# Quarter-wise output store, filler matmuls on the PE between stages, and an earlier zeroing of the expert scatter operands

A Trainium2 kernel in raw Bass, reviewed for correctness before it was run.

## The reference

~~~python
import jax, jax.numpy as jnp
from jax import lax
import numpy as np
D_MODEL = 1024
BATCH = 1
SEQ = 256
DEPTH = 2
N_MEM = 256
RET_HEADS = 4
RET_HEAD_DIM = 128
RET_WIDTH = RET_HEADS * RET_HEAD_DIM
RET_CHUNK = 128
CONV_CH = 512
CONV_WIDTH = 31
XATTN_HEADS = 4
XATTN_HEAD_DIM = 128
XATTN_WIDTH = XATTN_HEADS * XATTN_HEAD_DIM
N_EXPERTS = 16
N_GROUPS = 4
EXPERTS_PER_GROUP = N_EXPERTS // N_GROUPS
TOP_K = 2
D_EXPERT = 512
ROPE_BASE = 10000.0
EPS = 1e-6
IN_COLS = 4 * RET_WIDTH + 2 * CONV_CH + 2 * D_MODEL
kernel_name = 'hybrid_retention_conformer_xattn_grouped_moe'
def _rmsnorm(x, g):
    xf = x.astype(jnp.float32)
    y = xf * lax.rsqrt(jnp.mean(xf * xf, axis=-1, keepdims=True) + EPS)
    return (y * g.astype(jnp.float32)).astype(x.dtype)
def _rotary(t, positions):
    half = t.shape[-1] // 2
    inv_freq = ROPE_BASE ** (-jnp.arange(half, dtype=jnp.float32) / half)
    ang = positions.astype(jnp.float32)[:, None] * inv_freq[None, :]
    cos = jnp.cos(ang)[None, :, None, :]
    sin = jnp.sin(ang)[None, :, None, :]
    tf = t.astype(jnp.float32)
    t1, t2 = tf[..., :half], tf[..., half:]
    return jnp.concatenate([t1 * cos - t2 * sin, t2 * cos + t1 * sin], axis=-1).astype(t.dtype)
def _retention(q, k, v):
    b, s, h, dh = q.shape
    c = RET_CHUNK
    n = s // c
    log_gamma = jnp.log(1.0 - 2.0 ** (-5.0 - jnp.arange(h, dtype=jnp.float32)))
    qf = q.astype(jnp.float32).reshape(b, n, c, h, dh)
    kf = k.astype(jnp.float32).reshape(b, n, c, h, dh) * (dh ** -0.5)
    vf = v.astype(jnp.float32).reshape(b, n, c, h, dh)
    idx = jnp.arange(c, dtype=jnp.float32)
    diff = idx[:, None] - idx[None, :]
    decay = jnp.where(diff[None] >= 0.0,
                      jnp.exp(jnp.maximum(diff, 0.0)[None] * log_gamma[:, None, None]), 0.0)
    scores = jnp.einsum('bnihd,bnjhd->bnhij', qf, kf) * decay[None, None]
    inner = jnp.einsum('bnhij,bnjhe->bnihe', scores, vf)
    zeta = jnp.exp((c - 1.0 - idx)[None, :] * log_gamma[:, None])
    kv = jnp.einsum('bnjhd,hj,bnjhe->nbhde', kf, zeta, vf)
    chunk_decay = jnp.exp(c * log_gamma)[None, :, None, None]
    def step(state, kv_n):
        return chunk_decay * state + kv_n, state
    _, prev = lax.scan(step, jnp.zeros((b, h, dh, dh), jnp.float32), kv)
    xi = jnp.exp((idx + 1.0)[None, :] * log_gamma[:, None])
    cross = jnp.einsum('bnihd,nbhde,hi->bnihe', qf, prev, xi)
    return (inner + cross).reshape(b, s, h, dh)
def _conv_module(u, conv_w, conv_b, ln_g, ln_b, w_proj):
    a, g = jnp.split(u, 2, axis=-1)
    z = a * jax.nn.sigmoid(g)
    z = jnp.pad(z, ((0, 0), (CONV_WIDTH - 1, 0), (0, 0)))
    z = lax.conv_general_dilated(z, conv_w[:, None, :], window_strides=(1,), padding='VALID',
                                 dimension_numbers=('NWC', 'WIO', 'NWC'),
                                 feature_group_count=CONV_CH) + conv_b
    zf = z.astype(jnp.float32)
    mu = jnp.mean(zf, axis=-1, keepdims=True)
    var = jnp.mean(jnp.square(zf - mu), axis=-1, keepdims=True)
    zf = (zf - mu) * lax.rsqrt(var + EPS) * ln_g.astype(jnp.float32) + ln_b.astype(jnp.float32)
    z = jax.nn.silu(zf).astype(u.dtype)
    return z @ w_proj
def _cross_attention(h, mem_n, w_xq, w_xkv, w_xo):
    b, s, _ = h.shape
    m = mem_n.shape[1]
    q = (h @ w_xq).reshape(b, s, XATTN_HEADS, XATTN_HEAD_DIM)
    kv = (mem_n @ w_xkv).reshape(b, m, 2, XATTN_HEADS, XATTN_HEAD_DIM)
    k, v = kv[:, :, 0], kv[:, :, 1]
    sc = jnp.einsum('bshd,bmhd->bhsm', q.astype(jnp.float32), k.astype(jnp.float32)) * (XATTN_HEAD_DIM ** -0.5)
    p = jax.nn.softmax(sc, axis=-1)
    o = jnp.einsum('bhsm,bmhd->bshd', p, v.astype(jnp.float32)).astype(h.dtype)
    return o.reshape(b, s, XATTN_WIDTH) @ w_xo
def _grouped_moe(h, w_router, b_router, w_gate, w_up, w_down):
    b, s, d = h.shape
    t = h.reshape(b * s, d)
    scores = jax.nn.sigmoid(t.astype(jnp.float32) @ w_router.astype(jnp.float32))
    sel = scores + b_router.astype(jnp.float32)
    grp = sel.reshape(-1, N_GROUPS, EXPERTS_PER_GROUP)
    grp_score = jnp.sum(lax.top_k(grp, TOP_K)[0], axis=-1)
    best_group = jnp.argmax(grp_score, axis=-1)
    in_group = (jnp.arange(N_EXPERTS) // EXPERTS_PER_GROUP)[None, :] == best_group[:, None]
    _, e_idx = lax.top_k(jnp.where(in_group, sel, -jnp.inf), TOP_K)
    w_sel = jnp.take_along_axis(scores, e_idx, axis=-1)
    w_sel = w_sel / jnp.sum(w_sel, axis=-1, keepdims=True)
    gates = jnp.sum(jax.nn.one_hot(e_idx, N_EXPERTS, dtype=jnp.float32) * w_sel[..., None], axis=1)
    y = jnp.zeros((b * s, d), jnp.float32)
    for e in range(N_EXPERTS):
        he = jax.nn.silu(t @ w_gate[e]) * (t @ w_up[e])
        y = y + gates[:, e:e + 1] * (he @ w_down[e]).astype(jnp.float32)
    return y.astype(h.dtype).reshape(b, s, d)
def setup_inputs(seed: int = 0) -> dict:
    key = jax.random.key(seed)
    ks = jax.random.split(key, 32)
    f32 = jnp.float32
    def nrm(k, shape, fan_in, scale=1.0):
        return jax.random.normal(k, shape, f32) * (scale * fan_in ** -0.5)
    def gain(k, shape):
        return 1.0 + 0.05 * jax.random.normal(k, shape, f32)
    return {
        'x': jax.random.normal(ks[0], (BATCH, SEQ, D_MODEL), f32),
        'mem': jax.random.normal(ks[1], (BATCH, N_MEM, D_MODEL), f32),
        'positions': jnp.arange(SEQ, dtype=jnp.int32),
        'norm_mix_g': gain(ks[2], (DEPTH, D_MODEL)),
        'w_in': nrm(ks[3], (DEPTH, D_MODEL, IN_COLS), D_MODEL),
        'b_branch_gate': 0.02 * jax.random.normal(ks[4], (DEPTH, 2 * D_MODEL), f32),
        'ret_norm_g': gain(ks[5], (DEPTH, RET_WIDTH)),
        'w_ret_out': nrm(ks[6], (DEPTH, RET_WIDTH, D_MODEL), RET_WIDTH),
        'conv_w': nrm(ks[7], (DEPTH, CONV_WIDTH, CONV_CH), CONV_WIDTH),
        'conv_b': 0.02 * jax.random.normal(ks[8], (DEPTH, CONV_CH), f32),
        'conv_ln_g': gain(ks[9], (DEPTH, CONV_CH)),
        'conv_ln_b': 0.02 * jax.random.normal(ks[10], (DEPTH, CONV_CH), f32),
        'w_conv_out': nrm(ks[11], (DEPTH, CONV_CH, D_MODEL), CONV_CH),
        'w_mix_out': nrm(ks[12], (DEPTH, D_MODEL, D_MODEL), D_MODEL, 0.5),
        'norm_xattn_g': gain(ks[13], (DEPTH, D_MODEL)),
        'norm_mem_g': gain(ks[14], (DEPTH, D_MODEL)),
        'w_xq': nrm(ks[15], (DEPTH, D_MODEL, XATTN_WIDTH), D_MODEL),
        'w_xkv': nrm(ks[16], (DEPTH, D_MODEL, 2 * XATTN_WIDTH), D_MODEL),
        'w_xo': nrm(ks[17], (DEPTH, XATTN_WIDTH, D_MODEL), XATTN_WIDTH, 0.5),
        'norm_ffn_g': gain(ks[18], (DEPTH, D_MODEL)),
        'w_router': nrm(ks[19], (D_MODEL, N_EXPERTS), D_MODEL),
        'b_router': 0.01 * jax.random.normal(ks[20], (N_EXPERTS,), f32),
        'w_exp_gate': nrm(ks[21], (DEPTH, N_EXPERTS, D_MODEL, D_EXPERT), D_MODEL),
        'w_exp_up': nrm(ks[22], (DEPTH, N_EXPERTS, D_MODEL, D_EXPERT), D_MODEL),
        'w_exp_down': nrm(ks[23], (DEPTH, N_EXPERTS, D_EXPERT, D_MODEL), D_EXPERT, 0.5),
        'norm_final_g': gain(ks[24], (D_MODEL,)),
    }
def reference(x, mem, positions, norm_mix_g, w_in, b_branch_gate, ret_norm_g, w_ret_out,
              conv_w, conv_b, conv_ln_g, conv_ln_b, w_conv_out, w_mix_out,
              norm_xattn_g, norm_mem_g, w_xq, w_xkv, w_xo, norm_ffn_g,
              w_router, b_router, w_exp_gate, w_exp_up, w_exp_down, norm_final_g):
    b, s, _ = x.shape
    o_q, o_k, o_v, o_g = RET_WIDTH, 2 * RET_WIDTH, 3 * RET_WIDTH, 4 * RET_WIDTH
    o_c = o_g + 2 * CONV_CH
    for l in range(DEPTH):
        h = _rmsnorm(x, norm_mix_g[l])
        u = h @ w_in[l]
        q = _rotary(u[..., :o_q].reshape(b, s, RET_HEADS, RET_HEAD_DIM), positions)
        k = _rotary(u[..., o_q:o_k].reshape(b, s, RET_HEADS, RET_HEAD_DIM), positions)
        v = u[..., o_k:o_v].reshape(b, s, RET_HEADS, RET_HEAD_DIM)
        r = _retention(q, k, v)
        r = r * lax.rsqrt(jnp.mean(r * r, axis=-1, keepdims=True) + EPS)
        r = r.reshape(b, s, RET_WIDTH) * ret_norm_g[l].astype(jnp.float32)
        r = (jax.nn.silu(u[..., o_v:o_g].astype(jnp.float32)) * r).astype(x.dtype)
        y_ret = r @ w_ret_out[l]
        y_conv = _conv_module(u[..., o_g:o_c], conv_w[l], conv_b[l], conv_ln_g[l], conv_ln_b[l],
                              w_conv_out[l])
        gate = jax.nn.sigmoid(u[..., o_c:] + b_branch_gate[l])
        g_ret, g_conv = gate[..., :D_MODEL], gate[..., D_MODEL:]
        x = x + (g_ret * y_ret + g_conv * y_conv) @ w_mix_out[l]
        x = x + _cross_attention(_rmsnorm(x, norm_xattn_g[l]), _rmsnorm(mem, norm_mem_g[l]),
                                 w_xq[l], w_xkv[l], w_xo[l])
        x = x + _grouped_moe(_rmsnorm(x, norm_ffn_g[l]), w_router, b_router,
                             w_exp_gate[l], w_exp_up[l], w_exp_down[l])
    return _rmsnorm(x, norm_final_g)
_drawn_inputs = setup_inputs
def setup_inputs(seed=0):
    import zlib
    import numpy as np
    out = dict(_drawn_inputs(seed))
    spreads = {}
    factors = {'b_branch_gate': 3.062, 'conv_ln_b': 3.038, 'norm_mem_g': 2.825}
    for name, (base, spread) in spreads.items():
        noise = np.random.default_rng([zlib.crc32(name.encode()), seed]).standard_normal(out[name].shape)
        drawn = base * np.exp(spread * noise) if base else spread * noise
        out[name] = __import__('jax').numpy.asarray(drawn.astype(out[name].dtype))
    for name, factor in factors.items():
        out[name] = (out[name] * factor).astype(out[name].dtype)
    return out
~~~

## The kernel before

This version passed the check below.

Parts that the change does not touch are left out, as marked.

~~~python
from contextlib import ExitStack
import numpy as np
import concourse.bass as bass
from concourse import mybir
P = 128
D = 1024
S = 256
KD = D // P
TB = S // P
HEADS = 4
CB = 4
TAPS = 31
ZW = S + TAPS - 1
E = 16
SLOTS = 64
PAIRS = E // 2
CHUNK = 2048
RAW = 4
SPLIT = 4
DENSE = 36
PAIR = 12
AHEAD = SPLIT
EPS = 1e-6
SCALE = float(P) ** -0.5
BIG = 1e30
TWO_PI = 2.0 * np.pi
PI_A = 6.28125
PI_B = float(np.float32(np.floor((TWO_PI - PI_A) * 2.0 ** 20) / 2.0 ** 20))
PI_C = float(TWO_PI - PI_A - PI_B)
MAGIC = 12582912.0
C_ID, C_ONE, C_SWAP, C_BEFORE = 0, 128, 256, 384
C_BAND = 512
C_IOTA = C_BAND + 7 * 32
C_KEY4 = C_IOTA + (S // SLOTS + 1) * P
C_KEY16 = C_KEY4 + 4
C_EPS = C_KEY16 + 16
C_BOTH = C_EPS + 1
C_DECAY = C_BOTH + SLOTS
C_ALL = C_DECAY + HEADS * S
V_MIX, V_XATTN, V_MEM, V_FFN = 0, 8, 16, 24
V_BG = 32
V_RET = 48
V_CB, V_LG, V_LB = 52, 56, 60
V_TAP = 64
V_ALL = V_TAP + TAPS * CB
G_RT, G_BR, G_FREQ = 0, 128, 144
G_ALL = 145
# ... lines 48 to 50 left out
ALU = mybir.AluOpType
ACT = mybir.ActivationFunctionType
AX = mybir.AxisListType.X
DVE_LINKS = 46
(CH_CG, CH_CA, CH_Q, CH_K, CH_V, CH_SG, CH_G, CH_RET, CH_CONV, CH_MIX, CH_XQ, CH_XO) = (
    0, 2, 4, 6, 8, 10, 12, 21, 23, 26, 31, 34)
CH_XK, CH_XV = (20, 25), (30, 33)
JOBS_OF_CHUNK = [2 if CH_RET <= c < CH_XK[1] or c >= CH_XO else 1 for c in range(DENSE)]
JOB = [sum(JOBS_OF_CHUNK[:c]) for c in range(DENSE + 1)]
JOBS = JOB[DENSE]
RB = 4
JOBS_OF_BANK = [len(range(b, JOBS, RB)) for b in range(RB)]
H_H, H_MEMN, H_R, H_CZ, H_MIX, H_H2, H_O = 0, 4, 6, 7, 8, 10, 14
PIECES = 16
PLAIN = PIECES - 2
TAP_ORDER = [(w, k) for pair in ((0, 1), (2, 3)) for w in range(TAPS) for k in pair]
TAP_STEPS = [3] * 2 + [11] * 3 + [8] * 4 + [10] * 6
def build(nc, xT_d, memT_d, pos_d, const_d, vec_d, glob_d, dense_d, experts_d, out_d):
    depth = dense_d.shape[0]
    ctx = ExitStack()
    with ctx:
        def sb(name, cols, dt=F32, rows=P):
            return ctx.enter_context(nc.sbuf_tensor(name, [rows, cols], dt))
        def sem(name):
            return ctx.enter_context(nc.semaphore(name))
# ... lines 76 to 115 left out
        ps = [ctx.enter_context(nc.psum_tensor(f"bank{i}", [P, 512], F32)) for i in range(8)]
        R, M = ps[0:4], ps[4:8]
        GATE, UP, HT, GB = ps[0:4]
        DN = ps[4:8]
        GATHER_BANKS = (GB, GATE, UP, GB)
        ident = const[:, C_ID:C_ID + P]
        ones = const[:, C_ONE:C_ONE + P]
        swap = const[:, C_SWAP:C_SWAP + P]
        before = const[:, C_BEFORE:C_BEFORE + P]
        eps = const[:, C_EPS:C_EPS + 1]
        both = const[:, C_BOTH:C_BOTH + SLOTS]
        names = """const_in decay_in pos_in x_in mem_in out_sent hi_done split_done
            mem_squares mem_sum mem_root angle sin_done
            squares norm_sum norm_root normed plain_ready part_hi part_split
            proj_done qk_raw swapped rotated scores masked r_sum r_squares r_norm_sum r_root r_inverse r_factor
            z_made conv_tap ln_mean ln_centred ln_squares ln_var ln_root ln_scaled
            att_scores att_max att_exp att_probs att_T att_pT att_o att_copied
            logits router_sig tok_T tok_hi tok_split chosen ranks sweeps_known count_due
            expert_used zeroed onehot_ready gated_ready gathered xg_ready gate_copied up_copied turned he_silu
            he_split gatedT_psum gatedT_ready y_copied scattered added pair_link
            link start_link""".split()
# ... lines 137 to 166 left out
        def _(sp):
            def load(c, src, base=None):
                if base is not None:
                    sp.wait_ge(s["split_done"], base + c + 1)
                sp.dma_start(raw_chunk(c), src.rearrange("o p n -> p (o n)")).then_inc(landed[c % RAW], 16)
            sp.dma_start(xT[:].rearrange("p (k t) -> p k t", k=KD), xT_d).then_inc(s["x_in"], 16)
            sp.dma_start(glob[:], glob_d).then_inc(s["pos_in"], 16)
            sp.dma_start(pos_i, pos_d).then_inc(s["pos_in"], 16)
            sp.dma_start(const[:, :C_DECAY], const_d[:, :C_DECAY]).then_inc(s["const_in"], 16)
            sp.dma_start(vec[:], vec_d).then_inc(s["const_in"], 16)
            load(0, dense_d[0:1, 0])
            sp.dma_start(qk[:].rearrange("p (k t) -> p k t", k=KD), memT_d).then_inc(s["mem_in"], 16)
            for c in range(1, AHEAD):
                load(c, dense_d[0:1, c])
            sp.dma_start(const[:, C_DECAY:], const_d[:, C_DECAY:]).then_inc(s["decay_in"], 16)
            sp.sem_inc(s["split_done"], RAW)
            pairs_done = counter(sp)
            with sp.Fori(0, depth) as l:
                pairs = sp.snap(pairs_done)
                base = sp.snap(l * DENSE + pairs * PAIR)
                for c in range(AHEAD, DENSE):
                    load(c, dense_d[bass.ds(l, 1), c], base)
                for q in range(PAIR):
                    load(DENSE + q, experts_d[bass.ds(l * PAIRS, 1), q], base)
                n = iterations(sp, l)
                with sp.Fori(1, n) as it:
                    loop_base = sp.snap(base + (it * PAIR + DENSE))
                    for q in range(PAIR):
                        load(q, experts_d[bass.ds(l * PAIRS + it % PAIRS, 1), q], loop_base)
                sp.reg_add(pairs_done, pairs_done, n)
                next_base = sp.snap((l + 1) * DENSE + sp.snap(pairs_done) * PAIR)
                for c in range(AHEAD):
                    load(c, dense_d[bass.ds((l + 1) % depth, 1), c], next_base)
                sp.wait_ge(s["normed"], l * 4 + 4)
                sp.dma_start(qk[:].rearrange("p (k t) -> p k t", k=KD), memT_d).then_inc(s["mem_in"], 16)
            sp.wait_ge(s["mem_in"], (depth + 1) * 16)
            sp.wait_ge(s["plain_ready"], depth * PLAIN + 4)
            sp.dma_start(out_d, tmp[:].rearrange("p (k t) -> p k t", k=KD)).then_inc(s["out_sent"], 16)
            sp.wait_ge(s["out_sent"], 16)
        @block.tensor
        def _(pe):
            mm = nc.tensor.matmul
            def column_sum(out, squares, blocks):
                for k in range(blocks):
                    m = mm(out, ones, squares[:, k * S:(k + 1) * S], start=k == 0, stop=k == blocks - 1)
                return m
            def norm_sum(out, n, quarters=range(4)):
                for i in quarters:
                    pe.wait_ge(s["squares"], n * 4 + i + 1)
                    mm(out, ones, tmp[:, 2 * i * S:(2 * i + 1) * S], start=i == 0, stop=False)
                    m = mm(out, ones, tmp[:, (2 * i + 1) * S:(2 * i + 2) * S], start=False, stop=i == 3)
                    if i == 3:
                        m.then_inc(s["norm_sum"], 1)
            pe.wait_ge(s["const_in"], 32)
            norm_sum(HT[:, 0:S], 0)
            pe.wait_ge(s["mem_squares"], 1)
            column_sum(M[2][:, 0:S], gates[:, 2048:4096], KD).then_inc(s["mem_sum"], 1)
            pairs_done = counter(pe)
            with pe.Fori(0, depth) as l:
                pairs = pe.snap(pairs_done)
                base = pe.snap(l * DENSE + pairs * PAIR + RAW)
                def weights(c, chunk_base=base):
                    pe.wait_ge(s["split_done"], chunk_base + c + 1)
                    return part(whi, c), part(wlo, c)
                def bank(j):
                    if j >= RB:
                        freed(pe, l, j - RB)
                    return R[j % RB]
                def piece(i):
                    pe.wait_ge(s["part_split"], l * PIECES + i + 1)
                def project(c, src, piece0, blocks, rows, first=0):
                    hi, lo = weights(c)
                    for b in range(blocks):
                        j = JOB[c] + b // 2
                        out = (bank(j) if b % 2 == 0 else R[j % RB])[:, (b % 2) * S:(b % 2 + 1) * S]
                        for k in range(rows):
                            if first and b == 0 and k % (rows // first) == 0:
                                piece(piece0 + k // (rows // first))
                            w = slice((k * blocks + b) * P, (k * blocks + b + 1) * P)
                            x = slice(k * S, (k + 1) * S)
                            mm(out, hi[:, w], src[0][:, x], start=k == 0, stop=False)
# ... lines 248 to 251 left out
                def project_values(c, src):
                    hi, lo = weights(c)
                    out = bank(JOB[c])
                    for b in range(TB):
                        o = out[:, b * S:(b + 1) * S]
                        for k in range(KD):
                            x = slice(k * S + b * P, k * S + b * P + P)
                            w = slice(k * S, (k + 1) * S)
                            mm(o, src[0][:, x], hi[:, w], start=k == 0, stop=False)
                            mm(o, src[1][:, x], hi[:, w], start=False, stop=False)
                            m = mm(o, src[0][:, x], lo[:, w], start=False, stop=k == KD - 1)
                    m.then_inc(s["proj_done"], 1)
                A, B = (a_hi, a_lo), (b_hi, b_lo)
                rc = (a_hi[:, 1024:2048], a_lo[:, 1024:2048])
                for c in range(DENSE):
# ... lines 267 to 270 left out
                    elif c in CH_XK:
                        project(c, B, H_MEMN, 2, KD, first=2 * (c == CH_XK[0]))
                    elif c < CH_RET:
                        project(c, A, H_H, 2, KD, first=4 * (c == 0))
                    elif c < CH_CONV:
                        project(c, A, H_R, 4, CB, first=c == CH_RET)
                    elif c < CH_MIX:
                        project(c, rc, H_CZ, 4, CB, first=c == CH_CONV)
                    elif c < CH_XQ:
                        project(c, A, H_MIX, 2, KD, first=2 * (c == CH_MIX))
                    elif c < CH_XO:
                        project(c, A, H_H2, 2, KD, first=4 * (c == CH_XQ))
                    else:
                        project(c, A, H_O, 4, CB, first=2 * (c == CH_XO))
                    if CH_K <= c < CH_K + 4:
                        i = c - CH_K
                        pe.wait_ge(s["qk_raw"], l * 4 + i + 1)
                        mm(M[i][:], swap, qk[:, i * 512:(i + 1) * 512], start=True, stop=True).then_inc(s["swapped"], 1)
                    if c == 12:
                        pe.wait_ge(s["rotated"], l * 4 + 4)
                        for h in range(HEADS):
                            q = qk[:, h * S:(h + 1) * S]
                            k = qk[:, (HEADS + h) * S:(HEADS + h + 1) * S]
                            mm(M[h][:, 0:S], k[:, 0:P], q, start=True, stop=True)
                            mm(M[h][:, S:S + P], k[:, P:S], q[:, P:S], start=True, stop=True).then_inc(s["scores"], 1)
                    if c == 15:
                        pe.wait_ge(s["masked"], l * HEADS + HEADS)
                        for h in range(HEADS):
                            out = M[h // 2][:, (h % 2) * S:(h % 2 + 1) * S]
                            mm(out, v[:, h * P:(h + 1) * P], sT[:, h * 384:h * 384 + S], start=True, stop=False)
                            mm(out[:, P:S], v[:, 512 + h * P:512 + (h + 1) * P], sT[:, h * 384 + S:h * 384 + 384],
                               start=False, stop=True).then_inc(s["r_sum"], 1)
                    if c == 16:
                        for h in range(HEADS):
                            if h % 2 == 0:
                                pe.wait_ge(s["r_squares"], l * 2 + h // 2 + 1)
                            m = mm(M[2][:, 0:S], const[:, C_BAND + (3 - h) * 32:C_BAND + (3 - h) * 32 + P], tmp[:, h * S:(h + 1) * S],
                                   start=h == 0, stop=h == HEADS - 1)
                        m.then_inc(s["r_norm_sum"], 1)
                    if c == 18:
# ... lines 311 to 313 left out
                        for h in range(HEADS):
                            m = mm(M[2 + h // 2][:, (h % 2) * S:(h % 2 + 1) * S], ident[:, 32 * h:32 * h + 1].broadcast_to([P, P]),
                                   r_rms, start=True, stop=True)
                        m.then_inc(s["r_factor"], 1)
                    if c == 19:
                        pe.wait_ge(s["ln_squares"], l + 1)
                        column_sum(M[1][:, 0:S], tmp, CB).then_inc(s["ln_var"], 1)
                    if CH_MIX < c <= CH_MIX + 3:
                        norm_sum(M[2][:, 0:S], l * 3 + 1, (c - CH_MIX - 1,) if c < CH_MIX + 3 else (2, 3))
                    if c == CH_XO + 1:
                        norm_sum(M[2][:, 0:S], l * 3 + 2, (0, 1))
                    if c == CH_XQ + 1:
                        freed(pe, l, JOB[CH_XQ])
                        freed(pe, l, JOB[CH_XQ] + 1)
                        for h in range(HEADS):
                            for b in range(TB):
                                m = mm(M[h][:, b * S:(b + 1) * S], qx[:, h * S + b * P:h * S + b * P + P],
                                       kx[:, h * S:(h + 1) * S], start=True, stop=True)
                            m.then_inc(s["att_scores"], 1)
                    if c == CH_XV[1]:
                        for h in range(HEADS):
                            pe.wait_ge(s["att_probs"], l * HEADS + h + 1)
                            for k in range(TB):
                                for b in range(TB):
                                    p = (h * TB + b) * S + k * P
                                    m = nc.tensor.transpose(M[h][:, k * S + b * P:k * S + b * P + P], probs[:, p:p + P], ident)
                            m.then_inc(s["att_T"], 1)
                        freed(pe, l, JOB[CH_XV[1]])
                        for h in range(HEADS):
                            pe.wait_ge(s["att_pT"], l * HEADS + h + 1)
                            for k in range(TB):
                                m = mm(M[h // 2][:, (h % 2) * S:(h % 2 + 1) * S],
                                       vx[:, (h // 2) * 512 + k * S + (h % 2) * P:(h // 2) * 512 + k * S + (h % 2) * P + P],
                                       pT[:, (h * TB + k) * S:(h * TB + k + 1) * S], start=k == 0, stop=k == TB - 1)
                            m.then_inc(s["att_o"], 1)
                norm_sum(M[2][:, 0:S], l * 3 + 2, (2, 3))
                def logits(half_of_features):
                    for b in range(TB):
                        for k in range(half_of_features * 4, half_of_features * 4 + 4):
                            m = mm(R[2 * b][:, 0:E], tmp[:, k * S + b * P:k * S + b * P + P],
                                   glob[:, G_RT + k * E:G_RT + (k + 1) * E], start=k == 0, stop=k == KD - 1)
                    return m
                def turn_tokens(half_of_features):
                    for b in range(TB):
                        for q in range(4):
                            k = half_of_features * 4 + q
                            m = nc.tensor.transpose(M[2 * b + half_of_features][:, q * P:(q + 1) * P],
                                                    tmp[:, k * S + b * P:k * S + b * P + P], ident)
                        m.then_inc(s["tok_T"], 1)
                pe.wait_ge(s["normed"], l * 4 + 2)
                logits(0)
                turn_tokens(0)
                pe.wait_ge(s["normed"], l * 4 + 4)
                logits(1).then_inc(s["logits"], 1)
                turn_tokens(1)
                pe.wait_ge(s["chosen"], l + 1)
                mm(R[1][:, 0:2 * E], before, chosen, start=True, stop=False)
                mm(R[1][:, E:2 * E], ones, chosen[:, 0:E], start=False, stop=True)
                mm(R[1][:, 2 * E:3 * E], ones, chosen[:, 0:E], start=True, stop=False)
                mm(R[1][:, 2 * E:3 * E], ones, chosen[:, E:2 * E], start=False, stop=True).then_inc(s["ranks"], 1)
                def gather(i, out):
                    src = a_hi if i < 2 else a_lo
                    for k in range(4):
                        f = (i % 2) * 4 + k
                        for b in range(TB):
                            m = mm(out[:, k * P:(k + 1) * P], src[:, b * D + f * P:b * D + (f + 1) * P],
                                   onehot[:, b * P:(b + 1) * P], start=b == 0, stop=b == TB - 1)
                    m.then_inc(s["gathered"], 1)
                def scatter(i):
                    for k in range(2):
                        f = (2 * i + k) * P
                        for x in range(2):
                            m = mm(DN[i][:, k * S:(k + 1) * S], ye[:, x * D + f:x * D + f + P],
                                   gatedT[:, x * S:(x + 1) * S], start=x == 0, stop=x == 1)
                    m.then_inc(s["scattered"], 1)
                pe.wait_ge(s["zeroed"], l + 1)
                gathers = pe.snap(l + pairs)
                pe.wait_ge(s["onehot_ready"], gathers + 1)
                pe.wait_ge(s["tok_hi"], l * 4 + 4)
                for i in range(4):
                    if i == 2:
                        pe.wait_ge(s["tok_split"], l * 4 + 4)
                    if i == 3:
                        pe.wait_ge(s["xg_ready"], gathers * 4 + 1)
                    gather(i, GATHER_BANKS[i])
                n = iterations(pe, l)
                with pe.Fori(0, n) as it:
                    t = pe.snap(it + pairs)
                    g = pe.snap(t + l)
                    pair_base = pe.snap(t * PAIR + (l + 1) * DENSE + RAW)
                    pe.wait_ge(s["xg_ready"], g * 4 + 4)
                    for q in range(PAIR):
                        hi, lo = weights(q, pair_base)
# ... lines 407 to 433 left out
                        if q == 7:
                            pe.wait_ge(s["gatedT_ready"], t + 1)
                            pe.wait_ge(s["onehot_ready"], g + 2)
                            gather(0, GB)
                        if q in (5, 7):
                            x = q // 7
                            pe.wait_ge(s["gate_copied"], t * 2 + x + 1)
                            pe.wait_ge(s["up_copied"], t * 2 + x + 1)
                            if x == 1:
                                pe.wait_ge(s["he_split"], t * 2 + 1)
                            for f in range(8):
                                m = mm(HT[:, f * SLOTS:(f + 1) * SLOTS], gu[:, f * P:(f + 1) * P], both, start=True, stop=True)
                            m.then_inc(s["turned"], 1)
                        if q == 5:
                            pe.wait_ge(s["gated_ready"], t + 1)
                            for x in range(2):
                                for b in range(TB):
                                    m = nc.tensor.transpose(GB[:, x * S + b * P:x * S + b * P + P],
                                                            gated[:, (b * 2 + x) * P:(b * 2 + x + 1) * P], ident)
                            m.then_inc(s["gatedT_psum"], 1)
                        if 8 <= q <= 10:
                            if q == 10:
                                pe.wait_ge(s["xg_ready"], g * 4 + 5)
                            gather(q - 7, GATHER_BANKS[q - 7])
                pe.reg_add(pairs_done, pairs_done, n)
                after = pe.snap(pairs_done)
                pe.wait_ge(s["y_copied"], after * 4 + 4 * (l + 1))
                for i in range(4):
                    scatter(i)
                norm_sum(HT[:, 0:S], l * 3 + 3)
        @block.scalar
        def _(act):
            activate = nc.scalar.activation
            def copy(out, src):
                return activate(out, src, ACT.Copy)
            def square(i):
                q = slice(i * 512, (i + 1) * 512)
                activate(tmp[:, q], xT[:, q], ACT.Square, scale=D ** -0.5).then_inc(s["squares"], 1)
            def root(out, mean, scale=1.0):
                return activate(out, mean, ACT.Sqrt, bias=eps, scale=scale)
            def norm_root(l, n, bank):
                act.wait_ge(s["norm_sum"], l * 3 + n + 1)
                root(rstd[:], bank[:, 0:S]).then_inc(s["norm_root"], 1)
            def round_piece(l, i, dst, src):
                act.wait_ge(s["plain_ready"], l * PLAIN + i + 1)
                copy(dst, src).then_inc(s["part_hi"], 1)
            def round_h(l):
                for i in range(4):
                    h = slice(i * 512, (i + 1) * 512)
                    round_piece(l, H_H + i, a_hi[:, h], tmp[:, h])
            act.wait_ge(s["x_in"], 16)
            for i in range(4):
                square(i)
            act.wait_ge(landed[0], 16)
            copy(part(whi, 0), raw_chunk(0)).then_inc(s["hi_done"], 1)
            act.wait_ge(s["const_in"], 32)
            norm_root(0, 0, HT)
            act.wait_ge(s["mem_in"], 16)
# ... lines 492 to 501 left out
            pairs_done = counter(act)
            with act.Fori(0, depth) as l:
                pairs = act.snap(pairs_done)
                rounds = act.snap(l * (DENSE // RAW) + pairs * (PAIR // RAW))
                def round_chunk(c, from_round):
                    act.wait_ge(landed[c % RAW], (from_round + c // RAW + 1) * 16)
                    copy(part(whi, c), raw_chunk(c)).then_inc(s["hi_done"], 1)
                for c in range(AHEAD, DENSE + AHEAD):
# ... lines 510 to 544 left out
                    if u in CH_XV:
                        i = CH_XV.index(u)
                        copy(vx[:, i * 512:(i + 1) * 512], src[:]).then_inc(free, 1)
                    if CH_XQ <= u < CH_XO and u not in CH_XV:
                        i = u - CH_XQ
                        copy(qx[:, i * 512:(i + 1) * 512], src[:]).then_inc(free, 1)
                    if CH_MIX <= u < CH_MIX + 4:
                        freed(act, l, JOB[u])
                        square(u - CH_MIX)
                    if u >= CH_XO:
                        for j in (JOB[u], JOB[u] + 1):
                            freed(act, l, j)
# ... lines 557 to 562 left out
                    if u == 15:
                        for i in range(2):
                            act.wait_ge(s["r_sum"], l * HEADS + 2 * i + 2)
                            h = slice(i * 512, (i + 1) * 512)
                            copy(r[:, h], M[i][:])
                            activate(tmp[:, h], M[i][:], ACT.Square, scale=(2 * P) ** -0.5).then_inc(s["r_squares"], 1)
                    if u == 16:
                        act.wait_ge(s["r_norm_sum"], l + 1)
                        root(r_rms, M[2][:, 0:S], 2.0).then_inc(s["r_root"], 1)
                    if u == 18:
                        act.wait_ge(s["ln_centred"], l + 1)
                        activate(tmp[:, 0:1024], cz[:], ACT.Square, scale=(2 * CB * P) ** -0.5).then_inc(s["ln_squares"], 1)
                    if u == 19:
                        act.wait_ge(s["ln_var"], l + 1)
                        root(rstd[:], M[1][:, 0:S], 2.0).then_inc(s["ln_root"], 1)
                        round_piece(l, H_R, a_hi[:, 0:1024], r[:])
                    if u == 20:
                        act.wait_ge(s["ln_scaled"], l + 1)
                        for k in range(CB):
                            blk = cz[:, k * S:(k + 1) * S]
                            m = activate(blk, blk, ACT.Silu, scale=vcol(l, V_LG + k), bias=vcol(l, V_LB + k))
                        m.then_inc(s["plain_ready"], 1)
                        round_piece(l, H_CZ, a_hi[:, 1024:2048], cz[:])
                    if CH_CONV <= u < CH_XK[1]:
# ... lines 587 to 620 left out
                def keep_gathered(i, g, src):
                    act.wait_ge(s["gathered"], g * 4 + i + 1)
                    dst = xg[:].rearrange("p (x k h n) -> p x k h n", x=2, k=KD, h=2)
                    for x in range(2):
                        m = copy(dst[:, x, (i % 2) * 4:(i % 2) * 4 + 4, i // 2, :],
                                 src[:].rearrange("p (k x n) -> p k x n", k=4, x=2)[:, :, x, :])
                    m.then_inc(s["xg_ready"], 1)
                for i in range(4):
                    keep_gathered(i, g0, GATHER_BANKS[i])
                n = iterations(act, l)
                with act.Fori(0, n) as it:
# ... lines 632 to 634 left out
                    for q in range(PAIR):
# ... lines 636 to 640 left out
                        if q == 6:
                            act.wait_ge(s["gatedT_psum"], t + 1)
                            copy(gatedT, GB[:]).then_inc(s["gatedT_ready"], 1)
                        if q in (9, 11):
                            x = (q - 9) // 2
# ... lines 646 to 664 left out
        def _(dve):
# ... lines 666 to 715 left out
            with dve.Fori(0, depth) as l:
# ... lines 717 to 729 left out
                for c in range(AHEAD, DENSE + AHEAD):
# ... lines 731 to 735 left out
                    if u < 2:
                        for k in range(4 * u, 4 * u + 4):
                            m = ve.scalar_tensor_tensor(out=qk[:, k * S:(k + 1) * S], in0=qk[:, k * S:(k + 1) * S],
                                                        scalar=vcol(l, V_MEM + k), in1=rmem[:], op0=ALU.mult, op1=ALU.mult)
                        m.then_inc(s["plain_ready"], 1)
                    if u in (2, 3):
                        h = slice((u - 2) * 1024, (u - 1) * 1024)
# ... lines 743 to 774 left out
                    if u == 18:
# ... lines 776 to 787 left out
                        for i in range(2):
                            freed(dve, l, JOB[CH_SG] + i)
                        ve.tensor_tensor(r[:], r[:], sg[:], ALU.mult).then_inc(s["plain_ready"], 1)
                    if u == 20:
                        dve.wait_ge(s["ln_root"], l + 1)
# ... lines 793 to 800 left out
                    if CH_CONV <= u < CH_XK[1]:
                        for i in range(2):
                            j = JOB[u] + i
                            n = j - JOB[CH_CONV]
                            q = slice(n * 512, (n + 1) * 512)
                            ve.tensor_tensor(tmp[:, q], job(j)[:], gates[:, 2048 + n * 512:2048 + (n + 1) * 512], ALU.mult
                                             ).then_inc(bank_free[j % RB], 1)
                            freed(dve, l, j)
                            m = ve.tensor_tensor(mixin[:, q], mixin[:, q], tmp[:, q], ALU.add)
                        m.then_inc(s["plain_ready"], 1)
                    if CH_MIX <= u < CH_MIX + 4:
                        add_to_x(JOB[u])
                    if u >= CH_XO:
                        add_to_x(JOB[u])
                        add_to_x(JOB[u] + 1)
                    if u == CH_MIX + 3:
                        norm(l, 1, V_XATTN, link, "plain_ready", H_H2)
                    if u == DENSE - 1:
                        norm(l, 2, V_FFN, link, "normed")
# ... lines 820 to 833 left out
                                m = ve.scalar_tensor_tensor(out=acc, in0=src, scalar=vcol(l, V_TAP + w * CB + k), in1=acc,
                                                            op0=ALU.mult, op1=ALU.add)
                            m.then_inc(s["conv_tap"], 1)
                        taps_done += TAP_STEPS[u - CH_CA]
                    if CH_CONV <= u < CH_XK[1]:
                        i = u - CH_CONV
                        h = slice(i * 1024, (i + 1) * 1024)
                        rest_of_piece(l, H_MIX + i, a_lo[:, h], mixin[:, h], a_hi[:, h])
                    if u == CH_XQ + 1:
                        for h in range(HEADS):
                            dve.wait_ge(s["att_scores"], l * HEADS + h + 1)
                            cols = neg_max[:, h * TB:(h + 1) * TB]
                            link(ve.tensor_reduce(cols, M[h][:].rearrange("p (b m) -> p b m", b=TB), AX, ALU.max))
                            ve.tensor_scalar(cols, cols, -SCALE, None, ALU.mult).then_inc(s["att_max"], 1)
                        for h in range(HEADS):
                            dve.wait_ge(s["att_exp"], l * HEADS + h + 1)
                            cols = exp_sum[:, h * TB:(h + 1) * TB]
                            link(ve.reciprocal(cols, cols))
                            for b in range(TB):
                                i = h * TB + b
                                row = probs[:, i * S:(i + 1) * S]
                                m = ve.tensor_scalar(row, row, exp_sum[:, i:i + 1], None, ALU.mult)
                            m.then_inc(s["att_probs"], 1)
                    if u == CH_XV[1]:
                        for i in range(2):
                            h = slice(i * 512, (i + 1) * 512)
                            rest_of_piece(l, H_O + i, a_lo[:, h], M[i][:], a_hi[:, h])
                    if u == CH_XO:
                        ve.memset(ye, 0.0)
                        ve.memset(gatedT, 0.0).then_inc(s["zeroed"], 1)
                def rest_of_tokens(n, i):
                    dve.wait_ge(s["tok_hi"], l * 4 + n + 1)
                    q = slice(i * 512, (i + 1) * 512)
                    rest(a_lo[:, q], M[i][:], a_hi[:, q]).then_inc(s["tok_split"], 1)
                rest_of_tokens(0, 0)
                rest_of_tokens(1, 2)
                dve.wait_ge(s["router_sig"], l + 1)
                by16, by4 = [P, TB, E], [P, TB, 4]
                score3, sel3, keyed3, ch3, hot3, gate3 = (a.rearrange("p (b e) -> p b e", b=TB)
                                                          for a in (score, sel, keyed, chosen, hot2, gate))
                group3, in3 = (a.rearrange("p (b g) -> p b g", b=TB) for a in (group, ingroup))
                key4 = const[:, C_KEY4:C_KEY4 + 4].unsqueeze(1).broadcast_to(by4)
                key16 = const[:, C_KEY16:C_KEY16 + E].unsqueeze(1).broadcast_to(by16)
                link(ve.tensor_tensor(sel3, score3, glob[:, G_BR:G_BR + E].unsqueeze(1).broadcast_to(by16), ALU.add))
                s4 = sel.rearrange("p (g m) -> p g m", m=4)
                p4 = keyed.rearrange("p (g m) -> p g m", m=4)
                ve.tensor_tensor(p4[:, :, 0:3], s4[:, :, 0:3], s4[:, :, 1:4], ALU.add)
                ve.tensor_tensor(sums.rearrange("p (g m) -> p g m", m=4)[:, :, 0:2], s4[:, :, 0:2], s4[:, :, 2:4], ALU.add)
                link(ve.tensor_tensor(p4[:, :, 3:4], s4[:, :, 0:1], s4[:, :, 3:4], ALU.add))
                link(ve.tensor_tensor(p4[:, :, 0:2], p4[:, :, 0:2], sums.rearrange("p (g m) -> p g m", m=4)[:, :, 0:2], ALU.max))
                link(ve.tensor_reduce(group, p4, AX, ALU.max))
                def first_best(values, keys, shape, hot, scratch):
                    spread = best.unsqueeze(2).broadcast_to(shape)
                    link(ve.tensor_reduce(best, values, AX, ALU.max))
                    link(ve.tensor_tensor(scratch, values, spread, ALU.is_equal))
# ... lines 889 to 905 left out
                def make_onehot(it, twice=False):
                    pair = dve.snap(it % PAIRS)
                    slots = const[:, bass.ds(dve.snap(it // PAIRS * P) + C_IOTA, P if twice else SLOTS)]
                    for b in range(TB):
                        for x in range(2):
# ... lines 911 to 918 left out
                    m.then_inc(s["gated_ready" if twice else "onehot_ready"], 1)
                slots = const[:, C_IOTA:C_IOTA + SLOTS]
                for b in range(TB):
                    for x in range(2):
# ... lines 923 to 926 left out
                link(ve.tensor_reduce(best[:, 0:1], R[1][:, 2 * E:3 * E], AX, ALU.max))
                steps = const[0:1, C_IOTA + P:C_IOTA + 4 * P].rearrange("p (n m) -> p n m", m=P)[:, :, 0]
                link(ve.tensor_scalar(keyed[0:1, 0:3], steps, best[0:1, 0:1], None, ALU.is_le))
                link(ve.tensor_reduce(best[0:1, 0:1], keyed[0:1, 0:3], AX, ALU.add))
# ... lines 931 to 934 left out
                with dve.Fori(0, n) as it:
                    t = dve.snap(pairs + it)
                    g = dve.snap(t + l)
                    pair_base = dve.snap(t * PAIR + (l + 1) * DENSE)
                    for q in range(PAIR):
                        dve.wait_ge(s["expert_used"], t * PAIR + q + 1)
                        if q == 3:
                            make_onehot(dve.snap(it + 1))
                        rest_of_chunk(q + AHEAD, pair_base)
                        if q == 2:
                            make_onehot(it, twice=True)
                        if 1 <= q <= 4:
                            i = q - 1
# ... lines 948 to 998 left out
def kernel(x, mem, positions, norm_mix_g, w_in, b_branch_gate, ret_norm_g, w_ret_out, conv_w, conv_b, conv_ln_g,
# ... lines 1000 to 1042 left out
    args = [nc.dram_tensor(n, a.shape, mybir.dt.from_np(a.dtype), kind="ExternalInput").ap() for n, a in arrays.items()]
    out = nc.dram_tensor("out", (P, KD, S), F32, kind="ExternalOutput").ap()
# ... lines 1045 to 1048 left out
~~~

## The change

The output is stored in four quarters, each sent when the final norm has finished it, so that the store overlaps the rest of the norm. Short bursts of throw-away matmuls into the `GB` bank keep the PE array busy while it would otherwise wait on routing and on the norms, so that its clock stays up. The zeroing of `ye` and `gatedT` moves from chunk `CH_XO` to the end of the attention step, which takes it off the VectorE path that leads to the FFN norm.

~~~diff
--- before.py
+++ after.py
@@ -199,11 +199,13 @@
                     load(c, dense_d[bass.ds((l + 1) % depth, 1), c], next_base)
                 sp.wait_ge(s["normed"], l * 4 + 4)
                 sp.dma_start(qk[:].rearrange("p (k t) -> p k t", k=KD), memT_d).then_inc(s["mem_in"], 16)
             sp.wait_ge(s["mem_in"], (depth + 1) * 16)
-            sp.wait_ge(s["plain_ready"], depth * PLAIN + 4)
-            sp.dma_start(out_d, tmp[:].rearrange("p (k t) -> p k t", k=KD)).then_inc(s["out_sent"], 16)
-            sp.wait_ge(s["out_sent"], 16)
+            for i in range(4):
+                sp.wait_ge(s["plain_ready"], depth * PLAIN + i + 1)
+                sp.dma_start(out_d[:, 2 * i:2 * i + 2], tmp[:, i * 512:(i + 1) * 512].rearrange("p (k t) -> p k t", k=2)
+                             ).then_inc(s["out_sent"], 16)
+            sp.wait_ge(s["out_sent"], 64)
         @block.tensor
         def _(pe):
             mm = nc.tensor.matmul
             def column_sum(out, squares, blocks):
@@ -216,8 +218,11 @@
                     mm(out, ones, tmp[:, 2 * i * S:(2 * i + 1) * S], start=i == 0, stop=False)
                     m = mm(out, ones, tmp[:, (2 * i + 1) * S:(2 * i + 2) * S], start=False, stop=i == 3)
                     if i == 3:
                         m.then_inc(s["norm_sum"], 1)
+            def keep_clock(n):
+                for _ in range(n):
+                    mm(GB[:, 0:S], ones, const[:, 0:S], start=True, stop=True)
             pe.wait_ge(s["const_in"], 32)
             norm_sum(HT[:, 0:S], 0)
             pe.wait_ge(s["mem_squares"], 1)
             column_sum(M[2][:, 0:S], gates[:, 2048:4096], KD).then_inc(s["mem_sum"], 1)
@@ -359,14 +364,16 @@
                             k = half_of_features * 4 + q
                             m = nc.tensor.transpose(M[2 * b + half_of_features][:, q * P:(q + 1) * P],
                                                     tmp[:, k * S + b * P:k * S + b * P + P], ident)
                         m.then_inc(s["tok_T"], 1)
+                keep_clock(8)
                 pe.wait_ge(s["normed"], l * 4 + 2)
                 logits(0)
                 turn_tokens(0)
                 pe.wait_ge(s["normed"], l * 4 + 4)
                 logits(1).then_inc(s["logits"], 1)
                 turn_tokens(1)
+                keep_clock(8)
                 pe.wait_ge(s["chosen"], l + 1)
                 mm(R[1][:, 0:2 * E], before, chosen, start=True, stop=False)
                 mm(R[1][:, E:2 * E], ones, chosen[:, 0:E], start=False, stop=True)
                 mm(R[1][:, 2 * E:3 * E], ones, chosen[:, 0:E], start=True, stop=False)
@@ -460,8 +467,10 @@
                 pe.wait_ge(s["y_copied"], after * 4 + 4 * (l + 1))
                 for i in range(4):
                     scatter(i)
                 norm_sum(HT[:, 0:S], l * 3 + 3)
+                pe.wait_ge(s["xg_ready"], pe.snap((after + l + 1) * 4))
+                keep_clock(8)
         @block.scalar
         def _(act):
             activate = nc.scalar.activation
             def copy(out, src):
@@ -857,9 +866,8 @@
                     if u == CH_XV[1]:
                         for i in range(2):
                             h = slice(i * 512, (i + 1) * 512)
                             rest_of_piece(l, H_O + i, a_lo[:, h], M[i][:], a_hi[:, h])
-                    if u == CH_XO:
                         ve.memset(ye, 0.0)
                         ve.memset(gatedT, 0.0).then_inc(s["zeroed"], 1)
                 def rest_of_tokens(n, i):
                     dve.wait_ge(s["tok_hi"], l * 4 + n + 1)
~~~

## The check

The check is the build for the chip, then a run in the instruction-level simulator with its race detector on. The run must end, and the outputs must be finite and agree with the reference within bounds. The ways it can end:

A. it passes
B. a data race: two accesses to the same memory (SBUF, PSUM or DRAM) that nothing orders, a PSUM bank conflict among them
C. a semaphore race: a wait that different increments can meet, or an increment or clear that is not ordered with a wait and can change what the wait sees
D. deadlock or hang: instructions wait on each other for ever, whether the build finds the cycle, the simulator stops, or the run times out
E. NaN or inf turns up in an output or on the way
F. wrong values: finite, but they differ from the reference by more than the check allows
G. a read of memory that was never written or still holds another tile's data, or an access out of bounds
H. the build refuses the kernel: no space, an operand or instruction that the hardware rules do not allow, or a check of the builder such as low-precision accumulation
I. the chip stops the program with an error

## The review, before the run

**Filler writes to `GB`.** This is the main risk, because `GATE, UP, HT, GB = ps[0:4]` and `R = ps[0:4]` make `GB` the same bank as `R[3]`. A filler matmul must not overtake a reader of that bank.

*First burst, after the dense loop.*
- `JOBS_OF_CHUNK` gives two jobs to chunks 21 to 24, 34 and 35, so `JOB[34] = 38` and `JOBS = 42`. Jobs 38 to 41 use banks 2, 3, 0 and 1, so the last tenant of `R[3]` is job 39.
- VectorE reads job 39 in `add_to_x(JOB[u] + 1)` and frees the bank.
- ScalarE runs `freed(act, l, j)` for all four jobs around its squares.
- The PE's `norm_sum(M[2][:, 0:S], l * 3 + 2, (2, 3))` waits for the fourth square before `keep_clock(8)`.
- The chain VectorE, ScalarE, PE therefore orders the read before the overwrite.

*Second burst, after `turn_tokens(1)`.*
- Logits are in `R[0]` and `R[2]`, ranks go to `R[1]`, and turned tokens are in the M banks. Nothing visible reads `R[3]` here.
- The next real writer is `gather(0, GB)` on the same in-order engine. It starts its own groups.
- The logits groups in `R[0]` and `R[2]` are closed by then, and `start=True` clears only the bits of bank 3.

*Third burst, at the layer end.*
- The last tenant is `gather(3, GB)` at q = 10 of the last trip, which ScalarE reads in `keep_gathered`.
- Each layer gathers n + 1 sets, with four `xg_ready` increments per set. After layer l the total is `(after + l + 1) * 4`, exactly the new wait. For example, l = 0 with n = 8 gives 36.
- The next layer's `gathers * 4 + 1`, with `gathers = l + pairs`, agrees with that count.
- The earlier read `copy(gatedT, GB[:])` is fenced by `gatedT_ready`.
- There is no hang. `norm_sum(HT, l * 3 + 3)` already needs ScalarE work issued after its pair loop, so the increments are in by then.
- Next layer's job 3 writes the bank from the PE itself.

**Operands of the filler.** `const[:, 0:S]` is ident plus ones, inside the first constant DMA, and the PE waits for `const_in` 32. The output is 256 fp32 columns, within one bank.

**Earlier memset.** This place deserves the least trust, because the allocations of `ye` and `gatedT` are not shown and may overlay attention buffers. `ye` is 2048 columns wide, like `probs` and `pT`.
- The memsets follow both `rest_of_piece(l, H_O + i, ...)` calls. These read `M[0]` and `M[1]` and depend on ScalarE's rounded halves in `a_hi`.
- Those halves need `att_o` for all four heads. The PE signals that only after its last reads of `pT` and `vx`, its transposes of `probs`, and the chunk 33 projection from `b_hi` and `b_lo`.
- So even an overlay on any of these buffers is ordered.
- Chunks 34 and 35 still need `a_hi` and `a_lo`, but the gathers use those together with `ye` in flight, so they cannot share storage.
- The previous layer's scatter reads lie a full layer back.
- `zeroed` still rises once per layer against `l + 1`.

**Output store.**
- `plain_ready` rises 14 times per layer (H 4, mem 2, r 1, cz 1, mix 2, h2 4), which equals `PLAIN`. The final norm's quarters are therefore counts `depth * PLAIN + 1` to `+ 4`.
- ScalarE's `round_h` already relies on this per-quarter meaning for the same `tmp[:, i*512:(i+1)*512]` slices.
- VectorE writes later quarters while an earlier one is being sent, and the bytes are disjoint. No later stage overwrites `tmp`.
- Four DMAs of 16 give 64, and only the full sum meets `wait_ge(s["out_sent"], 64)`. The Trainium skill's DMA page warns about intermediate values on a shared semaphore, and none is used.
- Both sides have shape (128, 2, 256). `out_d[:, 2 * i:2 * i + 2]` selects the blocks that `tmp` holds at those columns.

**Build and numerics.** One more `pe.snap` uses the same kind of expression as its neighbours. The filler results are finite and never read, so no value changes.

Chances: A 89%, B 5%, C 1%, D 1%, E 0.5%, F 1.5%, G 0.5%, H 1%, I 0.5%.

Forecast: A

## The result

The version passed the check.

## Which parts matter

Each of these was run through the same check:

- the change without its part at lines 203 to 205 (from `sp.wait_ge(s["plain_ready"], depth * PLAIN + 4)`) of the kernel before: passed the check
- the change without its part at lines 464 to 464 (from `@block.scalar`) of the kernel before: passed the check

## Why

The version passed. Nothing below was shown by breaking it: both runs with a part left out passed too. They show that neither the quarter-wise store nor the layer-end burst is needed for correctness. The orderings below are read from the code.

**First burst into `GB`.** `GB` is `R[3]`, a projection bank.
- `JOB[34]` is 34 chunks plus 4 extra jobs from chunks 21 to 24, so 38. Jobs 38, 39, 40 and 41 land in banks 2, 3, 0 and 1. The last tenant of bank 3 is job 39.
- VectorE reads it at `add_to_x(JOB[u] + 1)`. ScalarE passes `freed(act, l, j)` for that job, and the PE passes `norm_sum(M[2][:, 0:S], l * 3 + 2, (2, 3))`, which waits for the fourth square.
- `keep_clock(8)` stands after that line, so the read is over.
- The earlier call for quarters `(0, 1)` at `c == CH_XO + 1` already waits for the second square, which seems to follow `freed` of job 39. The line that issues that square is left out, so whether a burst just before the `(2, 3)` call would also be ordered is not settled (not run).

**Second burst.** Logits use `R[0]` and `R[2]`, ranks use `R[1]`, and the turned tokens use the M banks. Bank 3 holds nothing awaited, and the next writer in the code shown is `gather(0, GB)` on the same engine. `start=True` clears only bank 3's bits, and no accumulation group is open there.

**Third burst.** The last reader of `GB` in the code shown is ScalarE's `keep_gathered` for `gather(3, GB)`.
- Each layer makes one set of four gathers before the pair loop and one per trip, so `xg_ready` rises by 4(n + 1). After layer l the total is `(after + l + 1) * 4`, which is the added wait. With n = 8 in layer 0 it is 36.
- A wait four too high would have stood for ever, since ScalarE's next `keep_gathered` copies need gathers that the PE issues after this wait. One too low would no longer cover the last copy by itself (neither was run).
- Whether `norm_sum(HT[:, 0:S], l * 3 + 3)` alone would order that copy is not settled. The ScalarE lines after its pair loop are left out, and the run with the part removed took out the burst along with the wait.

**Earlier zeroing.** The memsets now stand after both `rest_of_piece(l, H_O + i, a_lo[:, h], M[i][:], a_hi[:, h])` calls.
- Those need the attention output, which the PE signals only after its last reads of `probs`, `pT` and `vx`.
- The PE still meets one `zeroed` per layer at `pe.wait_ge(s["zeroed"], l + 1)`. No new wait arises.
- The allocations of `ye` and `gatedT` are left out. The pass says that any overlay present is ordered, but not which overlay exists. Above the two calls, an overlay on an attention buffer could have been written too early (not run).

**Output in quarters.** `plain_ready` rises 14 times per layer, which is `PLAIN`, so the final norm's quarters are `depth * PLAIN + 1` to `+ 4`.
- `round_piece` already reads the same 512-column slices of `tmp` on the same kind of count.
- Each store reads bytes that later quarters do not write. The column slice and `out_d[:, 2 * i:2 * i + 2]` name the same two blocks of 256.
- Four increments of 16 make the 64 awaited at the end. Waiting for 16 or 48 could have let the program end with a store still in flight (not run).

**Values.** The burst multiplies `ones` by loaded constants, is finite, and is never read.

## On a chip

A simulator pass does not show that three bursts of eight matmuls keep the PE clock up: the Trainium skill's TensorE page describes a free-running activity window of about 3.4 µs, and no timing is shown here. The bank orderings matter on silicon too, because the skill's PSUM page says a collision there raises an error and can corrupt data; here they rest on the semaphores read from the code.

## The review in hindsight

The forecast was right. The deciding step was naming the alias `GB` = `R[3]` and following the last tenant of that bank before each burst: job 39 through VectorE, ScalarE and the square count, then `keep_gathered` through `xg_ready` counted as four per set and n + 1 sets per layer. The store was closed by matching the 14 increments of `plain_ready` to `PLAIN`.

One sentence is firmer than the code shown. "`norm_sum(HT, l * 3 + 3)` already needs ScalarE work issued after its pair loop" rests on ScalarE lines that are left out. The count of `xg_ready` matches the new wait without that step, and the PE has issued every gather it counts by then, so the forecast did not depend on it.

The memset was rightly marked as the least certain place, and the argument through `att_o` covers an overlay on the attention buffers without knowing the allocation.

## What to carry to other kernels

When throw-away work is added to a shared PSUM bank, list every name of that bank and find its last real reader at each insertion point; the filler needs the same ordering as a real write. When one store is split into several, check that each part's semaphore count means exactly those columns and that the final wait is the full sum. When a memset moves earlier, check that the waits above its new place still cover every reader of whatever storage it may share.
